# A change to a kernel

A Trainium2 kernel in raw Bass. Each change is traced through the code before it is run; then its result is given, and at the end why.

## The inputs

From the reference program:

~~~python
D_MODEL = 1024
BATCH = 1
SEQ = 256
DEPTH = 4
N_MIXERS = 3
HEAD_DIM = 64
N_HEADS = 12
MIX_WIDTH = N_HEADS * HEAD_DIM
N_MEM = 256
N_MEM_HEADS = 4
MEM_WIDTH = N_MEM_HEADS * HEAD_DIM
ROPE_DIM = HEAD_DIM // 4
ROPE_THETA = 500000.0
POS_OFFSET_RANGE = 8192
IDX_HEADS = 8
IDX_DIM = 64
TOPK_MAX = 256
QBLOCK_A = 64
DIL_PAIRS = ((128, 1), (512, 4), (2048, 16))
B_GROUP_HEADS = 4
B_V_DIM = MIX_WIDTH // B_GROUP_HEADS
MOBA_BLOCK = 256
MOBA_TOPK = 3
QBLOCK_C = 16
D_FF = -(-8 * D_MODEL // (3 * 256)) * 256
ALPHA = (2 * DEPTH) ** 0.25
BETA = (8 * DEPTH) ** -0.25
LN_EPS = 1e-5
WIDTH_A = 3 * MIX_WIDTH + IDX_HEADS * IDX_DIM + IDX_HEADS + IDX_DIM + MEM_WIDTH
WIDTH_BC = 3 * MIX_WIDTH + MEM_WIDTH
DEPTH_2 = 2
CHUNK = 64
D_MIX = D_MODEL
D_RET = D_MIX // 2
D_SB = D_MIX - D_RET
RET_HEADS = 4
RET_HEAD_DIM = D_RET // RET_HEADS
SB_HEADS = 8
SB_HEAD_DIM = D_SB // SB_HEADS
Q_BLOCK = 128
ROPE_BASE = 10000.0
EPS = 1e-6
ADA_SCALE = 0.2
D_IN = sum(SPLIT_SIZES)
def setup_inputs(seed=0):
    out = dict(first_inputs(seed))
    for name, value in second_inputs(seed + 1).items():
        if name != "x":
            out[name + "_2"] = value
    return out
def setup_inputs(seed=0):
    import zlib
    import numpy as np
    out = dict(_drawn_inputs(seed))
    spreads = {}
    factors = {'mem_ln_g': 8.0,
     'mem_ln_b': 8.0,
     'idx_kn_g': 8.0,
     'idx_kn_b': 8.0,
     'norm_g_2': 8.0,
     'b_ada_2': 3.584,
     'final_g_2': 2.796}
    for name, (base, spread) in spreads.items():
        noise = np.random.default_rng([zlib.crc32(name.encode()), seed]).standard_normal(out[name].shape)
        drawn = base * np.exp(spread * noise) if base else spread * noise
        out[name] = __import__('jax').numpy.asarray(drawn.astype(out[name].dtype))
    for name, factor in factors.items():
        out[name] = (out[name] * factor).astype(out[name].dtype)
    return out
~~~

## The kernel

This version passes the check below. Parts that the changes do not touch are left out, as marked.

~~~python
from collections import namedtuple
from contextlib import ExitStack
import numpy as np
import concourse.bass as bass
from concourse import mybir
F32 = mybir.dt.float32
F32R = mybir.dt.float32r
BF16 = mybir.dt.bfloat16
I32 = mybir.dt.int32
ALU = mybir.AluOpType
ACT = mybir.ActivationFunctionType
AX = mybir.AxisListType
P = 128
D = 1024
SEQ = 256
RB = SEQ // P
KC = D // P
KINDS = "ABCA"
LAST = len(KINDS) - 1
HD = 64
# ... lines 21 to 23 left out
MEMW = MEM_H * HD
# ... lines 25 to 31 left out
DIL_V = MIX // DIL_H
# ... lines 33 to 39 left out
RET_H, RET_D = 4, 128
# ... lines 41 to 44 left out
BLK = 512
# ... lines 46 to 50 left out
BESIDE = MEMW + IDX_H + HD
# ... lines 52 to 54 left out
class Signal:
    def __init__(self, sem):
        self.sem, self.count, self.value = sem, 0, {}
    def hit(self, key=None, by=1):
        self.count += by
        if key is not None:
            self.value[key] = self.count
        return self.sem
    def at(self, key):
        return self.sem, self.value.get(key, -1)
    def now(self):
        return self.sem, self.count
class Ring:
# ... lines 68 to 72 left out
    def place(self, use):
        return self.places[use % len(self.places)]
    def sem(self, use):
        return self.sems[use % len(self.places)]
    def free(self, use):
        return self.sem(use), use // len(self.places)
    def out(self, use):
        return self.sem(use), use // len(self.places) + 1
class Issue:
    def __init__(self, engine):
        self.e, self.seen = engine, {}
    def wait_ge(self, sem, value):
        assert value >= 0
        if self.seen.get(sem.num, 0) < value:
            self.e.wait_ge(sem, value)
            self.seen[sem.num] = value
# ... lines 89 to 95 left out
    def wait_ge(self, sem, value):
        pass
Tile = namedtuple("Tile", "name layer cols what k0")
Gemm = namedtuple("Gemm", "tile rb half gen ring use kind part", defaults=(None,))
# ... lines 100 to 110 left out
class Plan:
    def __init__(self, gemm, wide, tr):
        self.gemms, self.wide, self.tr = gemm, wide, tr
        self.steps, self.tiles, self.ending = [], [], []
        self.owed, self.given_back, self.rounded, self.used, self.oldest = RING, 0, 0, {}, 0
        self.last, self.xt_uses, self.xt_last, self.before, self.gens = {}, {}, {}, {}, []
        self.blocks, self.ring_of, self.turns, self.units, self.unit_of = {}, {}, {}, {}, []
        self.row_turns, self.held = {}, False
        self.prob_user, self.ff_turn, self.up_use, self.down_tile = [], {}, {}, {}
# ... lines 120 to 128 left out
    def low(self):
        if self.held:
            return
        for _ in range(self.rounded):
# ... lines 133 to 145 left out
    def xt(self, gen, rb, groups=(0, 1)):
        if gen not in self.gens and gen[0] != "mem":
            self.before[gen] = self.gens[-1] if self.gens else None
            self.gens.append(gen)
        for g in groups:
            use = self.xt_uses[gen, rb, g] = self.tr.take()
            after = self.units[gen[1], rb][-1 if g else (2 if KINDS[gen[1]] == "B" and rb else 1)] if gen[0] == "mix" else None
            self.add("xt", Xt(gen, rb, g, use, after))
    def gemm(self, t, rb, half, gen, ring, use, kind="block", prompt=False, part=None):
        if part == 0:
            self.add("gemm", Gemm(t, rb, half, gen, ring, use, kind, part))
            return
        for r in range(RB) if kind in BOTH else (rb,):
# ... lines 159 to 165 stand in the diff
            self.oldest += 1
    def step_background(self):
        if self.background and next(self.background[0], self) is self:
            self.background.pop(0)
    def beside(self, *generators):
        self.background[:] = [self.abreast(*self.background, *generators)]
    def drain(self):
        while self.background:
            self.step_background()
    def on(self):
        self.step_background()
        self.split()
# ... lines 178 to 181 left out
    def block(self, name, layer, cols, gen, then, what="half", late=None, hooks=None):
        uses = [self.gemms.take() for _ in range(RB)]
        for half in range(2):
            t = self.tile(name, layer, cols, what, 4 * half)
            for rb in range(RB):
                if t == rb == 0:
                    self.gemm(t, rb, half, gen, "gemm", uses[rb], part=0)
                    self.xt(gen, 0, (1,))
                    self.xt(gen, 1, (0,))
                self.gemm(t, rb, half, gen, "gemm", uses[rb], part=1 if t == rb == 0 else None)
# ... lines 192 to 197 left out
                hooks[2 * half + rb]() if hooks else self.on()
    def block_turned(self, name, layer, cols, gen, then):
        uses = [self.gemms.take() for _ in range(2)]
        for half in range(2):
            t = self.tile(name, layer, cols, "half", 4 * half)
            for n in range(2):
                self.gemm(t, n, half, gen, "gemm", uses[n], "turned")
                if half:
                    then(n, uses[n], t)
                self.on()
    def group(self, blocks, gen, after, prompt=False, more=None):
        t = [[self.tile(name, layer, cols, what, 4 * half) for name, layer, cols, what, _ in blocks]
# ... lines 210 to 212 left out
        for rb in range(RB):
            uses = [self.gemms.take() for _ in blocks]
            for half in range(2):
                for n, (*_, then) in enumerate(blocks):
                    self.gemm(t[half][n], rb, half, gen, "gemm", uses[n], prompt=prompt)
# ... lines 218 to 220 left out
            if more:
                uses_more.append(self.wide.take())
                self.gemm(t_more, rb, 0, gen, "wide", uses_more[rb], prompt=prompt)
# ... lines 224 to 226 left out
    def second_half(self, block, gen, uses):
        t = self.tile(*block[:4], 4)
        for rb in range(RB):
            self.gemm(t, rb, 1, gen, "wide", uses[rb])
            block[-1](rb, uses[rb], t, "wide")
            self.on()
    def evacuate(self, where, silu=False, by=("act", "dve")):
        def then(rb, use, tile, ring="gemm"):
# ... lines 235 to 238 left out
    def turn(self, what, layer, rb, chunks, by):
        use = self.tr.take()
        self.turns.setdefault((what, layer), []).append(use)
        self.row_turns.setdefault((what, layer, rb), []).append(use)
        self.add("turn", Turn(what, layer, rb, use, tuple(chunks), by))
# ... lines 244 to 255 left out
    def abreast(*generators):
        left = list(generators)
        while left:
            left = [g for g in left if next(g, left) is not left]
# ... lines 260 to 271 left out
        for rb in range(RB):
# ... lines 273 to 279 left out
    def memory(self):
        self.first_memory_tile = len(self.tiles)
        for pair in PAIRS:
            for part, sort in (("keys", "memory"), ("values", "block")):
                uses = [self.gemms.take() for _ in range(2)]
                for half in range(2):
                    t = self.tile("w_mem_kv", pair, part, "pair", 4 * half)
                    for n in range(2):
# ... lines 288 to 292 left out
                        else:
                            self.on()
# ... lines 295 to 297 left out
    def memory_rows(self, g):
        def then():
            for rb in range(RB):
                self.xt(("mem",), rb, (g,))
            self.on()
        return then
    def ada_tile(self):
        layer, c, half = self.ada_left.pop(0)
        t = self.tile("w_ada_2", layer, c * BLK, "half", 4 * half)
        row = 6 * layer + c
# ... lines 308 to 312 left out
        for row in self.ada_waiting:
# ... lines 314 to 316 left out
    def indexer_rows(self, layer, rb):
# ... lines 318 to 322 left out
        self.turn("qi", layer, rb, range(4), "act")
        yield
        self.turn("ki", layer, rb, range(1), "act")
    def dots(self, layer, rb):
        per = 8 // (rb + 1)
        for g in range(0, IDX_H, per):
            heads = tuple(range(g, g + per))
# ... lines 330 to 339 left out
        for rb in range(RB):
            yield from self.dots(layer, rb)
        yield from self.top_scores(layer)
    def indexer_work(self, layer):
        for rb in range(RB):
            self.add("ki_stats", (layer, rb))
        for rb in range(RB):
            self.add("rope", ("qi", layer, rb))
        yield
        for rb in range(RB):
            self.add("ki_norm", (layer, rb))
        yield
        for rb in range(RB):
            self.turn("qi", layer, rb, range(4), "act")
        yield
        for rb in range(RB):
            self.turn("ki", layer, rb, range(1), "act")
        yield
        for rb in range(RB):
            yield from self.dots(layer, rb)
        yield from self.top_scores(layer)
    def turn_heads(self, layer, what, rb, steps=1):
        self.add("rope", (what, layer, rb))
        for _ in range(steps):
            yield
        self.turn(what, layer, rb, range(0, 4), "act")
        self.turn(what, layer, rb, range(4, 6), "act" if KINDS[layer] == "A" else "dve")
    def turn_both(self, layer, what):
        for rb in range(RB):
            yield from self.turn_heads(layer, what, rb, 2)
    def unit(self, layer, rb, kind, heads):
# ... lines 371 to 378 left out
        job = job._replace(turns=[self.tr.take() for _ in range(0, pieces, 4)])
# ... lines 380 to 385 left out
    def own_units(self, layer, rb):
        if KINDS[layer] == "B":
            per = 1 if rb else 2
            return [self.unit(layer, rb, "dil", tuple(range(h, h + per))) for h in range(0, DIL_H, per)]
        per = 4 if rb else 6
        return [self.unit(layer, rb, "own", tuple(range(h, h + per))) for h in range(0, NH, per)]
    def memory_unit(self, layer, rb):
        return self.unit(layer, rb, "mem", tuple(range(MEM_H)))
# ... lines 394 to 398 left out
        self.add("gain", (key, rb))
        self.add("bias", (key, rb))
    def feed_forward(self, layer):
        gen, out = ("ff", layer), ("ln2", layer)
        acc = [self.wide.take() for _ in range(RB)]
        def gate(step):
            def then(rb, use, tile):
                self.up_use[layer, step, rb] = use
                self.add("gate", Ff(layer, step, rb, use, tile))
            return then
        def turn(step):
            self.ff_turn[layer, step] = self.tr.take()
# ... lines 411 to 416 stand in the diff
        def late():
            self.xt(gen, 1)
        self.group([("w_gate_up", layer, step, "up", gate(step)) for step in range(2)], gen,
                   [[self.split, self.split, late, self.split], [self.split] * 4])
        turn(0)
        for step in range(2, FF_STEPS):
            if step == 2:
                self.add("ada_ones", layer)
            self.block("w_gate_up", layer, step, gen, gate(step), "up")
            self.ada_row()
            if step == 2 and layer == LAST:
                self.add("load_modulation", 0)
            if step == 3 and layer in (1, LAST):
                self.add("norm_rows", layer // 2)
            if step == 9 and layer in (1, LAST):
                self.add("modulation", layer // 2)
# ... lines 433 to 442 stand in the diff
        t = {step: down_tile(step) for step in steps}
        for rb in range(RB):
            for step in steps:
                if rb and step == FF_STEPS - 1 and layer == LAST:
                    down(step, t[step], rb, True, 0)
                    self.xt(("sin", 0), 0, (0,))
                    down(step, t[step], rb, True, 1)
                    self.xt(("sin", 0), 0, (1,))
                    continue
                down(step, t[step], rb, True)
                if rb == 0:
                    self.split()
                    if step == FF_STEPS - 3:
                        turn(FF_STEPS - 1)
                elif layer == LAST:
                    self.last_downs(step)
                elif step < FF_STEPS - 1:
# ... lines 460 to 462 left out
            for h in range(2):
                self.add("residual", Residual(out, rb, h, t[FF_STEPS - 1], "wide", acc[rb], h == 1))
# ... lines 465 to 467 left out
            elif rb:
# ... lines 469 to 486 left out
    def first_layer(self, layer):
        kind, gen, a, mix = KINDS[layer], ("in", layer), KINDS[:layer].count("A"), ("mix", layer)
        w_in = {"A": "w_in_a", "B": "w_in_b", "C": "w_in_c"}[kind]
        at = a if kind == "A" else 0
# ... lines 491 to 501 left out
        def queries(rb):
            def then():
                self.beside(self.turn_heads(layer, "q", rb))
                self.on()
# ... lines 506 to 509 left out
        def beside(hooks):
            uses = [self.gemms.take() for _ in range(RB)]
            for half in range(2):
                t = self.tile(w_in, at, None, "beside", 4 * half)
                for rb in range(RB):
                    self.gemm(t, rb, half, gen, "gemm", uses[rb], "beside")
# ... lines 516 to 518 left out
        def first_columns(more):
            halves = [self.tile(w_in, at, 3 * MIX, "half", 4 * half) for half in range(2)]
# ... lines 521 to 523 left out
            for rb in range(RB):
                use, use_ki = self.gemms.take(), self.gemms.take()
                uses_more.append(self.wide.take())
                for half in range(2):
                    self.gemm(halves[half], rb, half, gen, "gemm", use, prompt=True)
                    if half:
                        qi[-1](rb, use, halves[half])
                    self.on()
                self.gemm(t[0], rb, 0, gen, "gemm", use_ki, "beside", prompt=True)
                self.split()
                self.gemm(t[1], rb, 1, gen, "gemm", use_ki, "beside", prompt=True)
# ... lines 535 to 541 left out
                self.on()
                self.gemm(t_more, rb, 0, gen, "wide", uses_more[rb], prompt=True)
                self.step_background() if rb else self.on()
# ... lines 545 to 598 left out
        kind, mix = KINDS[layer], ("mix", layer)
# ... lines 600 to 625 left out
                self.gemm(tiles[half], n, half, gen, "gemm", use, sort)
# ... lines 627 to 655 left out
                job = Residual(key, rb, h, tile, "gemm", use, True)
# ... lines 657 to 728 left out
        for step in ((0,), (0, 1), (0, 1), (2, 1), (2, 3, 0), (1, 2, 3), (2, 3), (3,)):
# ... lines 730 to 736 left out
        for _ in range(steps):
# ... lines 738 to 743 left out
    def second_layer(self, layer):
        gen, mix = ("sin", layer), ("sout", layer)
# ... lines 746 to 764 left out
        def rows():
# ... lines 766 to 770 left out
        first = [rotations(0), rows] if layer == 0 else [rows_rotations, self.on]
# ... lines 772 to 800 left out
                late.append(Gated(layer, rb, h, tile, "gemm", use))
# ... lines 802 to 809 left out
        def first():
# ... lines 811 to 834 left out
        self.group([("w_out_2", layer, h * BLK, "half", sums(h)) for h in range(2)], mix,
                   [[self.split, self.split, first, second], [self.split, turned, third, last]], True)
# ... lines 837 to 844 left out
        for layer in range(len(KINDS)):
            self.first_layer(layer)
        for layer in range(DEPTH_2):
# ... lines 848 to 851 left out
    def number(self):
        self.places = [t for t, tile in enumerate(self.tiles) if tile.name != "w_ada_2"]
        self.place = {t: g for g, t in enumerate(self.places)}
        steps, highs, lows, done = [], iter(self.places), iter(self.places), 0
        for what, job in self.steps:
# ... lines 857 to 861 left out
            elif what == "low":
# ... lines 863 to 869 left out
def products(e, dst, a_hi, a_lo, b_hi, b_lo, first, last):
    e.matmul(dst, a_hi, b_hi, start=first, stop=False)
    e.matmul(dst, a_hi, b_lo, start=False, stop=False)
    return e.matmul(dst, a_lo, b_hi, start=False, stop=last)
def head_cols(t, h, s0, n):
    p0 = HD * (h % 2)
    return t[p0:p0 + HD, h // 2, s0:s0 + n]
# ... lines 877 to 884 left out
def accumulate(e, pieces, work, nk):
    banks = [pieces[n][0] for n, *_ in work]
    for i, (n, left, right, cols) in enumerate(work):
        dst = pieces[n][1] if cols is None else pieces[n][1][:, nk - cols:nk]
        m = e.matmul(dst, left, right, start=banks[i] not in banks[:i], stop=banks[i] not in banks[i + 1:])
# ... lines 890 to 892 left out
def place_left(engine, K, where):
    plan = K.plan
    if where[:2] == ("proj", 0) and where[2] > 1:
        for layer in range(1, len(KINDS)):
# ... lines 897 to 899 left out
    if where[0] == "proj2":
        part, layer = where[2], where[1]
        if part in (6, 7):
            for use in plan.turns["rq" if part == 6 else "rk", layer]:
                engine.wait_ge(*K.turned.at(use))
        elif part == 3:
# ... lines 906 to 908 left out
    if where[0] == "sq" and where[1] == 0:
        engine.wait_ge(*K.multiplied.at((plan.down_tile[LAST, FF_STEPS - 1], 1)))
def tensor_program(pe, K):
    e, plan, psum = pe.e, K.plan, K.psum
    def xt(j):
        stage, rb, g = j.gen[0], j.rb, j.g
        pe.wait_ge(*K.tr.free(j.use))
# ... lines 916 to 919 left out
        elif stage in ("in", "ff"):
            pe.wait_ge(*K.biased.at((("ln1", j.gen[1]) if stage == "ff" else ("ln2", j.gen[1] - 1), rb, g)))
            src = K.x[:, rb, :]
        elif stage == "mem":
            pe.wait_ge(*K.biased.at(("mem", rb, g)))
            src = K.mem_rows[:, rb, :]
        elif stage == "mix":
            pe.wait_ge(*K.tr.out(j.after.out))
            src = K.mixed[:, rb, :]
        elif stage == "sin":
            pe.wait_ge(*K.modulated.at((j.gen[1], rb, g)))
            src = K.rows2[:, rb, :]
        else:
            pe.wait_ge(*(K.sb_gated.at((j.gen[1], rb)) if g else K.ret_gated.at((j.gen[1], rb))))
            src = K.rows2[:, rb, :]
        for c in range(4):
            m = e.transpose(psum[:, K.tr.place(j.use), c * P:c * P + P], src[:, (4 * g + c) * P:(4 * g + c + 1) * P],
                            K.ident[:, :])
        m.then_inc(K.turned.hit(j.use), 1)
    def idle(count):
# ... lines 940 to 950 stand in the diff
            pe.wait_ge(*K.tr.out(plan.ff_turn[j.gen[1], j.half]))
            parts = (0, 1) if j.part is None else (j.part,)
            for h, c in ((h, c) for h in range(2) for c in parts):
                left = [v[:, c, rb * P:rb * P + P] for v in (K.ht_hi[j.half % 4], K.ht_lo[j.half % 4])]
                w = c * D + h * BLK
                m = products(e, psum[:, K.wide.place(j.use) + h, :], left[0], left[1], hi[:, w:w + BLK],
                             lo[:, w:w + BLK], first and c == 0, last and c == 1)
                if last and h == 0 and c == 1:
                    m.then_inc(K.multiplied.hit((j.tile, rb, 0)), 1)
        else:
            ring = K.gemms if j.ring == "gemm" else K.wide
            bank, half = ring.place(j.use), j.half
            w = {"beside": BESIDE, "queries": SEQ}.get(j.kind, BLK)
            if half == 0:
                pe.wait_ge(*ring.free(j.use))
            rows_hi, rows_lo = (K.mt_hi, K.mt_lo) if j.gen[0] == "mem" else (K.xt_hi, K.xt_lo)
            turned = j.kind in ("turned", "memory", "queries") or (j.kind, rb) == ("tail", 1)
            for r in range(RB) if j.kind in BOTH else (rb,):
                pe.wait_ge(*K.tr.out(plan.xt_uses[j.gen, r, half]))
            for k in range(4) if j.part is None else range(2 * j.part, 2 * j.part + 2):
                if j.tile < len(PIECES):
                    pe.wait_ge(*K.taken.at((j.tile, k * PIECES[j.tile] // 4)))
                kk = 4 * half + k
                at = (kk if j.kind == "queries" else k) * w
                first, last = kk == 0, kk == KC - 1
                if j.kind in BOTH:
                    for n in range(2):
                        dst, c = psum[:, bank, n * SEQ:n * SEQ + SEQ], at + rb * SEQ
                        cols = slice(c + n * P, c + n * P + P) if turned else slice(c, c + SEQ)
                        rows = slice(None) if turned else slice(n * P, n * P + P)
                        x_hi, x_lo, w_hi, w_lo = rows_hi[:, kk, rows], rows_lo[:, kk, rows], hi[:, cols], lo[:, cols]
                        both = (w_hi, w_lo, x_hi, x_lo) if turned else (x_hi, x_lo, w_hi, w_lo)
                        m = products(e, dst, *both, first and n == 0, last and n == 1)
                else:
                    left = [v[:, kk, rb * P:rb * P + P] for v in (rows_hi, rows_lo)]
                    m = products(e, psum[:, bank, 0:w], left[0], left[1], hi[:, at:at + w], lo[:, at:at + w], first, last)
        if j.part != 0:
            m.then_inc(K.multiplied.hit((j.tile, rb)), 1)
    def turn(j):
        rb, layer = j.rb, j.layer
        pe.wait_ge(*K.tr.free(j.use))
        if j.what in ("q", "k", "qi"):
            pe.wait_ge(*K.roped.at((j.what, layer, rb)))
        elif j.what == "ki":
# ... lines 995 to 998 left out
        for n, c in enumerate(j.chunks):
            m = e.transpose(psum[:, K.tr.place(j.use), n * P:n * P + P], src[:, c * P:c * P + P], K.ident[:, :])
        m.then_inc(K.turned.hit(j.use), 1)
    def dots(j):
        nk = (j.rb + 1) * P
        for what, rb in [("qi", j.rb)] + [("ki", rb) for rb in range(j.rb + 1)]:
            for use in plan.row_turns[what, j.layer, rb]:
                pe.wait_ge(*K.tr.out(use))
        pe.wait_ge(*K.wide.free(j.wide))
        m = accumulate(e, score_pieces(K, j.wide, len(j.heads), nk, False), [
            (n, head_cols(K.qit, h, j.rb * P, P), K.kit[HD * (h % 2):HD * (h % 2) + HD, 0:nk], None)
            for n, h in enumerate(j.heads)], nk)
        m.then_inc(K.scored.hit(j.wide), 1)
    def scores(j):
        rb, nk = j.rb, unit_keys(j)
# ... lines 1014 to 1016 left out
        pe.wait_ge(*K.wide.free(j.wide))
        pe.wait_ge(*K.ld_masks.at(0))
        if j.kind == "mem":
# ... lines 1020 to 1024 left out
            work = [(n, head_cols(K.qmt, h, rb * P, P), head_cols(K.mkt, h, 0, SEQ), None) for n, h in enumerate(j.heads)]
            bias = []
        elif j.kind == "dil":
            work = [(n * DIL + g, head_cols(K.qt, g * DIL_H + h, rb * P, P), head_cols(K.kt, g * DIL_H + h, 0, nk), None)
                    for n, h in enumerate(j.heads) for g in range(DIL)]
            bias = [K.m_pair[g] if rb else K.m_pair[g][:, P:2 * P] for _ in j.heads for g in range(DIL)]
        else:
            work = [(n, head_cols(K.qt, h, rb * P, P), head_cols(K.kt, h, 0, nk), None) for n, h in enumerate(j.heads)]
# ... lines 1033 to 1036 left out
        work += [(n, K.identb, b, b.shape[1]) for n, b in enumerate(bias)]
# ... lines 1038 to 1040 left out
    def turn_prob(j):
        nk, slot = unit_keys(j), j.prob % 2
        pieces = [(n, kb) for n in range(len(j.heads)) for kb in range(nk // P)]
        for g, use in enumerate(j.turns):
            pe.wait_ge(*K.tr.free(use))
# ... lines 1046 to 1049 left out
            for i, (n, kb) in enumerate(pieces[4 * g:4 * g + 4]):
# ... lines 1051 to 1053 left out
    def weigh(j):
        nk, slot, to = unit_keys(j), j.prob % 2, K.tr.place(j.out)
        pe.wait_ge(*K.tr.free(j.out))
        for use in j.turns:
            pe.wait_ge(*K.tr.out(use))
        for n, h in enumerate(j.heads):
            for kb in range(nk // P):
                if j.kind == "mem":
                    c0, w, rows = MEMW + h * HD, HD, K.kv
                else:
                    w, rows = DIL_V if j.kind == "dil" else HD, K.proj
# ... lines 1065 to 1070 left out
                if j.kind == "own" and c0 >= 4 * BLK:
                    right = K.last_values(j.layer, kb)[:, c0 - 4 * BLK:c0 - 4 * BLK + w]
                else:
                    right = rows[:, kb, c0:c0 + w]
# ... lines 1075 to 1077 left out
    def turn_h(j):
        layer, step = j
        use = plan.ff_turn[j]
        pe.wait_ge(*K.tr.free(use))
        for rb in range(RB):
# ... lines 1083 to 1088 left out
    def ada(j):
        pe.wait_ge(*K.tr.free(j.use))
# ... lines 1091 to 1094 left out
    def ret_scores(j):
        h, b = j.h, K.wide.place(j.wide)
        for use in plan.turns["rq", j.layer] + plan.turns["rk", j.layer]:
            pe.wait_ge(*K.tr.out(use))
        pe.wait_ge(*K.wide.free(j.wide))
# ... lines 1100 to 1102 left out
    def ret_weigh(j):
        h, s, to = j.h, K.ret_s[j.h % 2], K.tr.place(j.out)
        pe.wait_ge(*K.tr.free(j.out))
# ... lines 1106 to 1113 left out
    def sb_scores(j):
# ... lines 1115 to 1117 left out
        pe.wait_ge(*K.wide.free(j.wide))
# ... lines 1119 to 1123 left out
    def sb_later(j):
# ... lines 1125 to 1128 left out
        on = dict(start=False, skip_group_check=True)
# ... lines 1130 to 1137 left out
    def sb_weigh(j):
        to, weight = K.tr.place(j.out), K.sb_weight[j.pair % 2]
        pe.wait_ge(*K.tr.free(j.out))
# ... lines 1141 to 1157 left out
def scalar_program(act, K):
    e, plan, psum = act.e, K.plan, K.psum
    e.dma_start(K.ident[:, :], K.T["ident"]).then_inc(K.ld_ident.hit(0, 16), 16)
    for n in range(1, 2 * RB):
        rb, cols = n // 2, slice(n % 2 * BLK, n % 2 * BLK + BLK)
        e.dma_start(K.x[:, rb, cols], K.T["x"][rb * P:rb * P + P, cols]).then_inc(K.ld_x[n].hit(0, 16), 16)
    def high(t):
# ... lines 1165 to 1171 left out
        if g >= RING:
            act.wait_ge(*K.multiplied.at((plan.places[g - RING], plan.last[plan.places[g - RING]])))
        w = K.width(t)
        e.activation(K.w_hi[:, g % RING, 0:w], K.w_raw[:, r, 0:w], ACT.Copy).then_inc(K.high.hit(t), 1)
    def xt(j):
        hi = K.mt_hi if j.gen[0] == "mem" else K.xt_hi
        before = plan.before.get(j.gen)
        if before:
            act.wait_ge(*K.multiplied.at(plan.xt_last[before, j.rb]))
# ... lines 1181 to 1191 left out
    def evac(j):
        if j.by != "act":
            return
        act.wait_ge(*K.multiplied.at((j.tile, j.rb)))
# ... lines 1196 to 1200 left out
        layer, rb, use, tile = j
# ... lines 1202 to 1204 left out
    def turn(j):
# ... lines 1206 to 1211 left out
        e.activation(K.turn_to(j), v, ACT.Copy, scale=K.turn_scale(j.what)).then_inc(K.tr.sem(j.use), 1)
# ... lines 1213 to 1249 left out
        for g, use in enumerate(j.turns):
# ... lines 1251 to 1256 left out
    def gate(j):
        act.wait_ge(*K.multiplied.at((j.tile, j.rb)))
# ... lines 1259 to 1262 left out
    def turn_h(j):
        layer, step = j
        use = plan.ff_turn[j]
        if step > 3:
            act.wait_ge(*K.multiplied.at((plan.down_tile[layer, step - 4], 1)))
# ... lines 1268 to 1276 left out
        layer, rb = j
# ... lines 1278 to 1315 left out
    def final_halves(_):
# ... lines 1317 to 1321 left out
        e.dma_start(K.out[P:SEQ, BLK:D], K.last_rows[:, BLK:D]).then_inc(K.stored.hit(1, 16), 16)
# ... lines 1323 to 1331 left out
def vector_program(v, K):
    e, plan, psum = v.e, K.plan, K.psum
# ... lines 1334 to 1347 left out
    def ada_sum(t):
        r, tile = t % RAW, plan.tiles[t]
        acc = K.ada_acc[tile.cols // BLK % 2]
# ... lines 1351 to 1365 left out
    def xt(j):
        hi, lo = (K.mt_hi, K.mt_lo) if j.gen[0] == "mem" else (K.xt_hi, K.xt_lo)
        at = (slice(None), slice(4 * j.g, 4 * j.g + 4), slice(j.rb * P, j.rb * P + P))
# ... lines 1369 to 1371 left out
    def rope_tables(_):
# ... lines 1373 to 1383 left out
        for rb in range(RB):
            e.tensor_scalar(K.ang[:, rb, :], K.inv[:, :], K.pos[:, rb:rb + 1], None,
                            ALU.mult).then_inc(K.stepped.hit(), 1)
        ang, turn, cos = K.ang[:, :, :], K.turns[:, :, :], K.rope_c[:, :, :]
        v.wait_ge(*K.stepped.now())
        e.tensor_scalar(turn, ang, float(1.0 / two_pi), magic, ALU.mult, ALU.add).then_inc(K.stepped.hit(), 1)
        v.wait_ge(*K.stepped.now())
        e.tensor_scalar(turn, turn, magic, None, ALU.subtract).then_inc(K.stepped.hit(), 1)
        for part in parts:
# ... lines 1393 to 1398 left out
        e.tensor_scalar(turn, cos, pi, -two_pi, ALU.is_gt, ALU.mult).then_inc(K.stepped.hit(), 1)
        v.wait_ge(*K.stepped.now())
        e.tensor_tensor(cos, cos, turn, ALU.add).then_inc(K.stepped.hit(), 1)
# ... lines 1402 to 1416 left out
    def residual(j):
        row, source = K.x[:, j.rb, halves[j.h]], K.gemms if j.ring == "gemm" else K.wide
        bank = source.place(j.use) + (j.h if j.key[0] == "ln2" else 0)
        v.wait_ge(*K.multiplied.at((j.tile, j.rb) if j.key[0] == "ln1" or j.h else (j.tile, j.rb, 0)))
# ... lines 1421 to 1431 left out
        key, rb = j
        aggregate(rb, 2, 0, key)
    def gain(j):
        key, rb = j
        at = int(key == "mem")
        rows = K.mem_rows if key == "mem" else K.x
# ... lines 1438 to 1443 left out
    def bias(j):
        key, rb = j
        at = int(key == "mem")
        rows = K.mem_rows if key == "mem" else K.x
# ... lines 1448 to 1455 left out
    def evac(j):
        if j.by != "dve":
            return
        v.wait_ge(*K.multiplied.at((j.tile, j.rb)))
# ... lines 1460 to 1467 left out
        both = rows[:, :, 0:2 * half].rearrange("p h (n d) -> p h n d", d=half)
# ... lines 1469 to 1476 left out
    def rope(j):
        what, layer, rb = j
# ... lines 1479 to 1484 left out
        rows = K.turn_source(what, rb, layer)[:, 0:heads * HD].rearrange("p (h d) -> p h d", d=HD)
        rotary(rows, heads, ROPE_HALF, K.rope_c[:, rb, :], K.rope_s[:, rb, :],
               [K.rope_t[:, k, 0:2 * heads * ROPE_HALF] for k in range(2)], K.roped, j)
    def turn(j):
# ... lines 1489 to 1494 left out
    def evac_ki(j):
        layer, rb, use, tile = j
        bank, rows = psum[:, K.gemms.place(use), MEMW:BESIDE], K.idx[:, rb, :]
        v.wait_ge(*K.multiplied.at((tile, rb)))
        e.tensor_scalar(rows[:, IDX_W:IDX_W + IDX_H], bank[:, 0:IDX_H], float((IDX_H * HD) ** -0.5), None,
                        ALU.mult).then_inc(K.stepped.hit(), 1)
        e.tensor_copy(rows[:, IDX_W + IDX_H:IDX_W + IDX_H + HD],
                      bank[:, IDX_H:IDX_H + HD]).then_inc(K.keys_out.hit((layer, rb)), 1)
    def ki_stats(j):
        layer, rb = j
        v.wait_ge(*K.keys_out.at((layer, rb)))
        e.bn_stats(K.stats[:, rb, 0, :], K.idx[:, rb, IDX_W + IDX_H:IDX_W + IDX_H + HD]).then_inc(K.stepped.hit(), 1)
        aggregate(rb, 1, 0, ("ki", layer))
    def ki_norm(j):
        layer, rb = j
        a, at = KINDS[:layer].count("A"), IDX_W + IDX_H
# ... lines 1511 to 1524 left out
    def dots(j):
        rb, nk = j.rb, (j.rb + 1) * P
        v.wait_ge(*K.ld_causal.at(0))
        v.wait_ge(*K.wide.out(j.wide))
        for n, h in enumerate(j.heads):
            at = n % 2 * BLK + n // 2 * nk
            acc = K.score[:, rb, 0:nk] if h else K.causal[:, (1 - rb) * P:(1 - rb) * P + nk]
# ... lines 1532 to 1539 left out
        layer, n = j
        at = [K.score[:, rb, 0:(rb + 1) * P] for rb in range(RB)]
        v.wait_ge(*K.dots_added.now())
        v.wait_ge(*K.stepped.now())
        for rb in range(RB):
            e.max(K.top8[:, rb, :], at[rb]).then_inc(K.topped[rb].hit(), 1)
        for rb in range(RB):
# ... lines 1547 to 1550 left out
        for rb in range(RB):
# ... lines 1552 to 1582 left out
        for g, use in enumerate(j.turns):
# ... lines 1584 to 1601 left out
    def gate(j):
        bank = psum[:, K.gemms.place(j.use), :]
        v.wait_ge(*K.silu_done.at((j.layer, j.step, j.rb)))
        if j.step > 1:
            v.wait_ge(*K.turned.at(plan.ff_turn[j.layer, j.step - 2]))
        e.tensor_tensor(K.ff_h[j.step % 2][:, j.rb, :], K.ff_silu[j.step % 2][:, j.rb, :], bank[:, FF_STEP:BLK],
                        ALU.mult).then_inc(K.gemms.sem(j.use), 1)
    def turn_h(j):
        use, at = plan.ff_turn[j], j[1] % 4
        v.wait_ge(*K.ht_high.at(j))
        e.tensor_tensor(K.ht_lo[at], psum[:, K.tr.place(use), :].rearrange("p (c s) -> p c s", s=SEQ),
                        K.ht_hi[at].bitcast(F32), ALU.subtract).then_inc(K.tr.sem(use), 1)
# ... lines 1614 to 1625 left out
        bank = K.tr.place(j.use)
# ... lines 1627 to 1631 left out
        for row in range(6 * layer, 6 * layer + 6):
# ... lines 1633 to 1638 left out
        layer, rb = j
# ... lines 1640 to 1643 left out
        layer, rb = j
# ... lines 1645 to 1653 left out
    def rotate(j):
        layer, c, rb = j
# ... lines 1656 to 1659 left out
        rows = K.part2(c)[:, rb, :].rearrange("p (h d) -> p h d", d=RET_D)
# ... lines 1661 to 1671 left out
    def ret_norm(j):
        h, rows = j.h, K.rows2[:, :, j.h * P:j.h * P + P]
        v.wait_ge(*K.tr.out(j.out))
        v.wait_ge(*K.stepped.now())
        for rb in range(RB):
            e.bn_stats(K.stats[:, rb, h, :], rows[:, rb, :]).then_inc(K.stepped.hit(), 1)
        v.wait_ge(*K.stepped.now())
        for rb in range(RB):
            e.bn_aggr(K.agg[:, rb, h, :], K.stats[:, rb, h, :]).then_inc(K.stepped.hit(), 1)
        v.wait_ge(*K.stepped.now())
        for rb in range(RB):
# ... lines 1683 to 1686 left out
        for rb in range(RB):
# ... lines 1688 to 1690 left out
        layer, rb = j
# ... lines 1692 to 1722 left out
        layer, rb = j
        row = K.rows2[:, rb, 512:1024]
# ... lines 1725 to 1728 left out
    def add_gated(j):
        source = K.gemms if j.ring == "gemm" else K.wide
        t = K.tmp2[:, (2 * j.h + j.rb) * BLK:(2 * j.h + j.rb) * BLK + BLK]
        row = K.x[:, j.rb, halves[j.h]]
        v.wait_ge(*K.ld_gate.at(j.layer))
        v.wait_ge(*K.multiplied.at((j.tile, j.rb)))
# ... lines 1735 to 1767 left out
def gpsimd_program(pool, K):
    e, plan, T = pool.e, K.plan, K.T
    def rows(vec):
        return vec.partition_broadcast(P)
    e.dma_start(K.pos_i[:, :], T["positions"]).then_inc(K.ld_pos.hit(0, 16), 16)
    e.dma_start(K.inv[:, :], rows(T["inv_freq"])).then_inc(K.ld_inv.hit(0, 16), 16)
    pool.wait_ge(*K.raw[0].at(3))
    for rb in range(RB):
        e.dma_start(K.mem_rows[:, rb, :], T["mem"][rb * P:rb * P + P, :]).then_inc(K.ld_mem[rb].hit(0, 16), 16)
    def small(_):
        for a in range(KINDS.count("A")):
            e.dma_start(K.kn_par[:, 2 * a, :], rows(T["idx_kn_g"][a])).then_inc(K.ld_kn[2 * a].hit(0, 16), 16)
            e.dma_start(K.kn_par[:, 2 * a + 1, :], rows(T["idx_kn_b"][a])).then_inc(K.ld_kn[2 * a + 1].hit(0, 16), 16)
# ... lines 1781 to 1783 left out
    def load_norm(key):
# ... lines 1785 to 1789 left out
        e.dma_start(K.par[:, 0:D], rows(g)).then_inc(K.ld_gain.hit(key, 16), 16)
        e.dma_start(K.par[:, D:2 * D], rows(b)).then_inc(K.ld_bias.hit(key, 16), 16)
# ... lines 1792 to 1816 left out
        for rb in range(RB):
# ... lines 1818 to 1830 left out
        row = 6 * layer + 2
# ... lines 1832 to 1853 left out
    def load_final(_):
        pool.wait_ge(*K.modulated.at((DEPTH_2 - 1, 1, 1)))
        e.dma_start(K.shift_row(1), rows(T["final_g_2"])).then_inc(K.ld_final.hit(0, 16), 16)
# ... lines 1857 to 1880 left out
class Kernel:
    def __init__(self, nc, ctx, T, out):
        self.T, self.out = T, out
        def sb(name, shape, dt=F32):
            return ctx.enter_context(nc.sbuf_tensor(name, shape, dt))
        def semaphore(name):
            return ctx.enter_context(nc.semaphore(name))
        def signal(name):
            s = Signal(semaphore(name))
            self.signals.append(s)
            return s
# ... lines 1892 to 1898 left out
        with ExitStack() as scope:
            scope.enter_context(nc.sbuf_tensor("below_memt", [P, 4096], F32))
            self.mt_hi = scope.enter_context(nc.sbuf_tensor("memt_high", [P, KC, SEQ], F32R))
            self.mt_lo = scope.enter_context(nc.sbuf_tensor("memt_low", [P, KC, SEQ], F32R))
        with ExitStack() as scope:
            scope.enter_context(nc.sbuf_tensor("below_ht", [P, 2048], F32))
            ht_hi = scope.enter_context(nc.sbuf_tensor("ht_high", [P, 4, 2, SEQ], F32R))
            ht_lo = scope.enter_context(nc.sbuf_tensor("ht_low", [P, 4, 2, SEQ], F32R))
        self.ht_hi, self.ht_lo = [[t[:, n, :, :] for n in range(4)] for t in (ht_hi, ht_lo)]
        with ExitStack() as scope:
            scope.enter_context(nc.sbuf_tensor("below_ada", [P, 12288], F32))
# ... lines 1910 to 1912 left out
        with ExitStack() as scope:
            scope.enter_context(nc.sbuf_tensor("below_keep_high", [P, 2048], F32))
            keep_hi = scope.enter_context(nc.sbuf_tensor("keep_high", [P, 2, 2, 384], F32R))
        with ExitStack() as scope:
            scope.enter_context(nc.sbuf_tensor("below_keep_low", [P, 8704], F32))
# ... lines 1918 to 1922 left out
        self.par = sb("norm_params", [P, 2 * D])
        self.proj = arena[:, 0:5120].rearrange("p (r c) -> p r c", r=RB)
        self.mixed = self.proj[:, :, 0:D]
# ... lines 1926 to 1958 left out
        self.kn_par = sb("idx_norm_params", [P, 4, HD])
# ... lines 1960 to 1979 left out
        self.shift_rows, self.gate_row = [arena[:, 7168:8192], self.par[:, 0:D]], self.par[:, D:2 * D]
# ... lines 1981 to 1993 left out
        self.psum = ctx.enter_context(nc.psum_tensor("psum", [P, 8, BLK], F32))
        self.gemms = Ring([semaphore(f"product_{n}_out") for n in range(2)], (0, 1))
        self.wide = Ring([semaphore(f"wide_{n}_out") for n in range(2)], (2, 4))
        self.tr = Ring([semaphore(f"turn_{n}_out") for n in range(2)], (6, 7))
        self.first_raw = [[signal(f"first_raw_{t}_{n}") for n in range(count)] for t, count in enumerate(PIECES)]
        self.zeroed, self.keys_out = signal("zeroed"), signal("keys_out")
        self.raw = [signal(f"w_raw_{n}") for n in range(RAW)]
        self.high, self.taken, self.multiplied = signal("w_high"), signal("w_taken"), signal("multiplied")
        self.turned, self.xt_high, self.scored = signal("turned"), signal("xt_high"), signal("scored")
        self.ld_x = [signal(f"ld_x{n}") for n in range(2 * RB)]
        self.ld_mem = [signal(f"ld_mem{rb}") for rb in range(RB)]
        self.ld_kn = [signal(f"ld_kn{n}") for n in range(4)]
        self.ld_gain, self.ld_bias, self.ld_kv = signal("ld_gain"), signal("ld_bias"), signal("ld_kv")
        self.parked = {layer: signal(f"parked_{layer}") for layer in range(1, len(KINDS))}
        self.ld_ident, self.ld_pos, self.ld_inv = signal("ld_ident"), signal("ld_pos"), signal("ld_inv")
        self.ld_causal, self.ld_masks, self.ld_c = signal("ld_causal"), signal("ld_masks"), signal("ld_c")
        self.ld_ada, self.ld_decay, self.ld_ret = signal("ld_ada"), signal("ld_decay"), signal("ld_ret")
        self.ld_tri, self.ld_strict, self.ld_strict_b = signal("ld_tri"), signal("ld_strict"), signal("ld_strict_b")
        self.ld_gain2, self.ld_final, self.stored = signal("ld_gain2"), signal("ld_final"), signal("stored")
        self.half_neg_set, self.angles, self.rope_ready = signal("half_neg"), signal("angles"), signal("rope_ready")
        self.cond_silu = signal("cond_silu")
        self.summed, self.ada_added = signal("ada_summed"), signal("ada_added")
        self.ada_high_made, self.ada_low_made = signal("ada_high"), signal("ada_low")
        self.stepped, self.variance = signal("vector_step"), signal("variance")
        self.inverse_root, self.gained, self.biased = signal("inverse_root"), signal("gained"), signal("biased")
        self.roped, self.rotated, self.ki_doubled = signal("roped"), signal("rotated"), signal("ki_doubled")
        self.dots_added, self.chosen = signal("dots_added"), signal("chosen")
        self.topped = [signal(f"topped_{rb}") for rb in range(RB)]
        self.found_max, self.inverted, self.joined = signal("found_max"), signal("inverted"), signal("joined")
        self.silu_done, self.ht_high = signal("silu_done"), signal("ht_high")
        self.ld_scale, self.ld_norm_g, self.ld_shift = signal("ld_scale"), signal("ld_norm_g"), signal("ld_shift")
        self.ld_gate, self.modulation_made = signal("ld_gate"), signal("modulation_made")
        self.norm_rows_set = signal("norm_rows_set")
        self.mods_stored = [signal(f"mods_stored_{layer}") for layer in range(DEPTH_2)]
        self.squared, self.modulated = signal("squared"), signal("modulated")
        self.ret_gated, self.sb_gated, self.gated = signal("ret_gated"), signal("sb_gated"), signal("gated")
        self.softened, self.kept, self.later_added = signal("softened"), signal("kept"), signal("later_added")
        self.keep_high, self.keep_low, self.tri_made = signal("keep_high"), signal("keep_low"), signal("tri_made")
        self.finished, self.finished_last, self.last_gained = signal("finished"), signal("finished_last"), signal("last_gained")
        self.stored_half = signal("stored_half")
        self.plan = Plan(self.gemms, self.wide, self.tr)
    def width(self, t):
        return KC // 2 * BESIDE if self.plan.tiles[t].what == "beside" else TW
    def part2(self, c):
        return self.parts[c]
    def kv_made(self, layer):
        return self.kv_later[layer - 1] if layer else self.kv
    def kv_ready(self, layer):
        pair = next(pair for pair in PAIRS if layer in pair)
        return [self.made(("keys", pair), pair.index(layer))] + [self.made(("values", pair), rb) for rb in range(RB)]
    def last_values(self, layer, rb):
        if layer == 0:
            return (self.zeros32, self.ret_s[1][:, 0:MEMW])[rb]
        return self.proj[:, rb, 4 * BLK:3 * MIX]
# ... lines 2048 to 2066 left out
        bank = self.psum[:, self.ring(j.ring).place(j.use), :]
# ... lines 2068 to 2070 left out
    def evac_scale(self, where, rb):
        if where[0] == "sq":
            return SB_D ** -0.5
        return HD ** -0.5 if where[0] == "qm" or where[0] == "tail" and rb else 1.0
    def halved(self, t, whole=False):
        return self.taken.at(t if t >= len(PIECES) else (t, PIECES[t] - 1 if whole else 0))
    def piece_cols(self, t):
        w = TW // PIECES[t]
        return [slice(n * w, n * w + w) for n in range(PIECES[t])]
    def ring(self, name):
        return self.gemms if name == "gemm" else self.wide
    def made(self, where, n):
        return self.ring(self.plan.ring_of.get(where, "gemm")).out(self.plan.blocks[where, n])
    def turn_source(self, what, rb, layer):
        if what in ("qi", "ki"):
            return self.idx[:, rb, 0:IDX_W] if what == "qi" else self.idx[:, rb, IDX_W + IDX_H:IDX_W + IDX_H + 2 * HD]
# ... lines 2087 to 2090 left out
    def turn_to(self, j):
        cols = slice(j.rb * P, j.rb * P + P)
# ... lines 2093 to 2096 left out
    def turn_scale(self, what):
        return HD ** -0.5 if what == "q" else 1.0
    def unit_pieces(self, j):
        return unit_keys(j) // P * len(j.heads)
def stack_kernel(nc, T, out):
    with ExitStack() as ctx:
        K = Kernel(nc, ctx, T, out)
# ... lines 2104 to 2110 left out
        def _(e):
            sync_program(Issue(e), K)
        @block.tensor
        def _(e):
            tensor_program(Issue(e), K)
        @block.scalar
        def _(e):
            scalar_program(Issue(e), K)
        @block.vector
        def _(e):
            vector_program(Issue(e), K)
        @block.gpsimd
        def _(e):
# ... lines 2124 to 2126 left out
def pack_weights(order, inputs):
# ... lines 2128 to 2131 left out
    for n, (name, layer, cols, what, k0) in enumerate(order):
        m = inputs[name][layer[0] if what == "pair" else layer]
        r = slice(k0 * P, k0 * P + 4 * P)
        if what == "half" and isinstance(cols, tuple):
# ... lines 2136 to 2139 left out
        elif what == "half":
            own = m[r, cols:cols + BLK]
        elif what == "pair":
            c0 = MEMW if cols == "values" else 0
            own = np.concatenate([inputs[name][n][r, c0:c0 + MEMW] for n in layer], axis=1)
        elif what == "beside":
            c0 = 3 * MIX + IDX_W
            own = np.concatenate([m[r, 4 * BLK:3 * MIX], m[r, c0:c0 + IDX_H + HD]], axis=1)
        elif what == "queries":
            own = m[:, m.shape[1] - MEMW:]
        elif what == "up":
# ... lines 2151 to 2163 left out
        same = (q - s) % dil == 0
# ... lines 2165 to 2171 left out
    half = RET_D // 2
# ... lines 2173 to 2211 left out
~~~

## The check

Each version is built for the chip and then run in the instruction-level simulator with its race detector on. The run must end, and the outputs must be finite and agree with the reference within bounds. A version can fail by a data race, a semaphore race, a deadlock, NaN or inf, wrong values, a read of memory that it has not written, or a refusal by the build. The simulator fills memory that was never written with NaN and refuses most reads of bytes that still belong to an earlier tile. The race detector takes semaphore waits and drains, with what follows from them, as order. Queue order serves between TensorE's matmuls and transposes, except in the row-tile case below; on another engine it does not order a compute instruction's write after an earlier compute instruction's read, whatever the distance. It also counts as data races, when nothing orders them, two engines on one PSUM bank and 32-partition quadrant, reads included; two matmuls from different row tiles of one tiling mode into one bank and quadrant; and two Pool instructions in which different Q7 cores both read or both write the same 16 partitions, the cores being counted from each operand's start partition. A wait on an engine's compute instruction covers its earlier compute instructions. Most reads of SBUF or PSUM bytes last written under another tensor's name are refused, padding included.

## Change 1, to the kernel above

~~~diff
--- before.py
+++ after.py
@@ -159,7 +159,7 @@
             self.xt_last[gen, r] = t, rb
         self.last[t] = rb
         self.add("gemm", Gemm(t, rb, half, gen, ring, use, kind, part))
-        self.used[t] = self.used.get(t, 0) + 1
+        self.used[t] = self.used.get(t, 0) + (RB if kind == "down_both" else 1)
         while self.used.get(self.oldest) == RB or self.oldest < t and self.tiles[self.oldest].name == "w_ada_2":
             back = self.tiles[self.oldest].name != "w_ada_2"
             self.given_back, self.owed = self.given_back + (back and not prompt), self.owed + (back and prompt)
@@ -411,6 +411,11 @@
             self.add("turn_h", (layer, step))
         def down(step, t, rb, prompt=False, part=None):
             self.gemm(t, rb, step, ("h", layer), "wide", acc[rb], "down", prompt, part)
+        def down_both(step):
+            t = down_tile(step)
+            self.gemm(t, RB - 1, step, ("h", layer), "wide", tuple(acc), "down_both")
+            for _ in range(RB):
+                self.on()
         def down_tile(step):
             t = self.down_tile[layer, step] = self.tile("w_down", layer, step, "down", 0)
             return t
@@ -433,10 +438,7 @@
             turn(step - 1)
             if step < FF_STEPS - 1:
                 if step > 2:
-                    t = down_tile(step - 3)
-                    for rb in range(RB):
-                        down(step - 3, t, rb)
-                        self.on()
+                    down_both(step - 3)
                 if 2 < step < 9:
                     self.ada_tile()
         steps = range(FF_STEPS - 4, FF_STEPS)
@@ -940,11 +942,28 @@
         pe.wait_ge(*K.zeroed.at(0))
         for _ in range(count):
             e.matmul(psum[:, K.wide.place(0), :], K.zeros[:, 0:P], K.zeros[:, :], start=True, stop=True)
+    def down_both(j, hi, lo):
+        first = j.half == 0
+        if first:
+            for use in j.use:
+                pe.wait_ge(*K.wide.free(use))
+        pe.wait_ge(*K.tr.out(plan.ff_turn[j.gen[1], j.half]))
+        rows = (slice(0, HD), slice(HD, P))
+        for c in range(2):
+            for n, (left, right) in enumerate(((K.ht_hi, hi), (K.ht_hi, lo), (K.ht_lo, hi))):
+                for turn, h in ((0, 0), (0, 1), (1, 0), (1, 1)):
+                    for at in range(2):
+                        r, w = (turn + at) % 2, c * D + h * BLK
+                        m = e.matmul(psum[:, K.wide.place(j.use[r]) + h, :], left[j.half % 4][rows[at], c, r * P:r * P + P],
+                                     right[rows[at], w:w + BLK], start=first and c == n == turn == 0, stop=False)
+        return m
     def gemm(j):
         s, rb = plan.place[j.tile] % RING, j.rb
         hi, lo = K.w_hi[:, s, :], K.w_lo[:, s, :]
         pe.wait_ge(*K.halved(j.tile))
-        if j.kind == "down":
+        if j.kind == "down_both":
+            m = down_both(j, hi, lo)
+        elif j.kind == "down":
             first, last = j.half == 0, j.half == FF_STEPS - 1
             if first:
                 pe.wait_ge(*K.wide.free(j.use))
~~~

### Trace

1. The diff, hunk by hunk.
 - `Plan.gemm`: `self.used[t]` grows by `RB` (2) for kind `"down_both"`, else by 1. It touches the give-back count of weight slots.
 - `feed_forward`, new `down_both(step)`: takes one down tile, records one `Gemm` with `rb = RB - 1`, `use = tuple(acc)`, then calls `self.on()` twice.
 - `feed_forward`, the step loop: two `down` calls and two `on()` calls become `down_both(step - 3)`.
 - `tensor_program`, new `down_both(j, hi, lo)`: 64-row matmuls from `K.ht_hi`/`K.ht_lo` and the weight slot into the `wide` banks of both row blocks.
 - `tensor_program.gemm`: dispatches on the new kind. The shared tail hits `K.multiplied` at `(j.tile, rb)`.

2. Slot accounting. Previously each down tile added 1 twice. Now it adds 2 once, so `self.used.get(self.oldest) == RB` is met after one gemm. Could `used` overshoot RB and stall `oldest`? Each early down tile appears in only one call, so it goes 0 to 2 exactly. `self.last[t] = rb` is 1, as it was after the second old call. `high` waits on `K.multiplied.at((place, plan.last[place]))`, that is `(t, 1)`, which the new tail hits. This closes.

3. Trips of the planner. `D_FF = -(-8192 // 768) * 256 = 11 * 256 = 2816`, so at 256 columns per step there are 11 steps, which agrees with `range(FF_STEPS - 4, FF_STEPS)` picking up 7 to 10. In the loop, `step > 2` and `step < FF_STEPS - 1` give steps 3 to 9, hence `down_both(0)` to `down_both(6)`. Steps 7 to 10 keep `down` with K=128. No step is lost or doubled.

4. Who waits on `(tile, 0)` for an early down tile? `turn_h` on the scalar engine waits at `(plan.down_tile[layer, step - 4], 1)`. The printed `residual` waits use `t[FF_STEPS - 1]`, which is still made by `down`. The `sq` wait uses `(plan.down_tile[LAST, FF_STEPS - 1], 1)`. No printed wait asks for the missing key 0. `Signal.at` would return -1 and trip the assert if one did; none seen does.

5. Waits inside the new program. For `j.half == 0` both accumulators are awaited: `for use in j.use: pe.wait_ge(*K.wide.free(use))`. Formerly the two were awaited in turn. The earlier users of banks 2 to 5 were issued before these steps under both orders, since `acc` was taken at the head of `feed_forward`; joining the two waits places no new producer behind them. `pe.wait_ge(*K.tr.out(plan.ff_turn[j.gen[1], j.half]))` covers the reads of `ht_hi` and `ht_lo`. `K.halved(j.tile)` covers the weights. No cycle shows.

6. Operand legality. `left[j.half % 4]` is a [128, 2, 256] view; `[rows[at], c, r * P:r * P + P]` gives [64, 128]. The right operand is [64, 512] at the same start partition, 0 or 64. The output is [128, 512] fp32, exactly one 2 KiB bank. `head_cols` already uses 64-partition operands at 0 and 64. The contraction rows match on both sides, so legality closes on shapes.

7. Arithmetic. For r = 0: turn 0, at 0 gives rows 0 to 63; turn 1, at 1 gives rows 64 to 127. For r = 1: turn 0, at 1 gives rows 64 to 127; turn 1, at 0 gives rows 0 to 63. Each (r, h, c) gets both halves of all three products hi·hi, hi·lo, lo·hi. The sums are complete.

8. Start flags. `start=first and c == n == turn == 0` is true for four matmuls at half 0: (h0, at0) bank 2, (h0, at1) bank 4, (h1, at0) bank 3, (h1, at1) bank 5, with `wide` places 2 and 4 (or the two swapped, by use parity). Each bank is cleared once, by the first matmul issued there. In issue order the values would be right.

9. Row tiles against banks. One pass with c = 0, n = 0, taking `acc` as banks 2/3 and 4/5:
 - #0 rows 0 to 63, bank 2; #1 rows 64 to 127, bank 4
 - #2 rows 0 to 63, bank 3; #3 rows 64 to 127, bank 5
 - #4 rows 0 to 63, bank 4; #5 rows 64 to 127, bank 2
 - #6 rows 0 to 63, bank 5; #7 rows 64 to 127, bank 3
 
 Each adjacent pair goes to different banks, which looks like the purpose of the rotation. Does it also separate different row tiles on one bank? #0 writes bank 2 from the lower row tile and #5 writes bank 2 from the upper one. #1 and #4 do the same on bank 4. All outputs span 128 partitions, so all four quadrants are shared.

10. What orders #0 before #5? Between them stand only matmuls. There is no `pe.wait_ge` after the two waits at the head, no semaphore increment inside the loops, and no drain; the only `then_inc` is on the final `m`. The check states that queue order does not serve across row tiles of one tiling mode that write one bank and quadrant. The Trainium skill's PSUM page says different row tiles may not access one bank at the same time, that software must synchronise them, and that two such writes raise a collision on one bank and quadrant. The TensorE page also reports that matmuls start and finish in program order, but finishing order does not stop concurrent row tiles from overlapping in time, and the check does not accept that order across such row tiles. The rotation sets distance but no order.

11. Could the tiling-mode clause excuse it? Both operands have 64 rows and 128 columns of weights, so #0 and #5 are of one tiling mode at row positions 0 and 64. The clause applies exactly. By contrast, `dots` reads scores at `n % 2 * BLK + n // 2 * nk`, which puts even and odd heads, that is the two row tiles, in different banks. The new code gives up that separation.

12. Later passes repeat it: with n = 1 the lower tile returns to bank 2 right after #5 and #7, again unordered. Waits between successive calls do not help, because the conflict lies within a single call.

13. Weighing. Accounting, waits, shapes and sums close. The conflict in steps 9 and 10 occurs on every schedule, in the first `down_both(0)` of layer 0, before any output exists. The forecast is a data race: two TensorE row tiles writing one PSUM bank and quadrant with nothing between them.

Verdict before the run: it fails with a data race (chance of passing: 5 in 100).

### Result

The version failed with a data race.

~~~text
PsumBankConflict: PSUM bank conflict (core 0): PE WRITE(psum) and the earlier PE WRITE(psum) both use PSUM bank 4, partitions 0-31, and nothing orders them: the earlier instruction is PE instruction #1213 and engine PE is only synchronized with PE instructions through #1155. PSUM collision: two Tensor Engine matmuls from different row tiles (stationary operands at SBUF partitions 64 and 0, tiling mode 64x128) write the same PSUM bank quadrant (partitions 0-127 and 0-127) without ordering. The PE array runs different row tiles of one tiling mode concurrently; on trn2 this is NRT error 1004 (PSUM_COLLISION) at 4 or more fp32 columns per matmul and silently wrong sums at 1-2 columns.
Prior Instruction I-1955 :  PE Matmult out=[dt.float32@psum_set+2048:[[4096, 128], [1, 512]]] in=[dt.float32r@w_high_set+661504:[[10240, 64], [1, 512]], dt.float32r@ht_high_set+131200:[[2048, 64], [1, 128]]] start_tensor_calc=True stop_tensor_calc=False tile_size=(64, 128) tile_position=(64, 0) 
Current Instruction I-1958 :  PE Matmult out=[dt.float32@psum_set+2048:[[4096, 128], [1, 512]]] in=[dt.float32r@w_high_set+6144:[[10240, 64], [1, 512]], dt.float32r@ht_high_set+128:[[2048, 64], [1, 128]]] start_tensor_calc=False stop_tensor_calc=False tile_size=(64, 128) tile_position=(0, 0) 
~~~

## Trying a fix

Steps 9 and 10 found it: I-1955 at tile_position (64, 0) and I-1958 at (0, 0) are #1 and #4, both on PSUM bank 4. Each change of `turn` needs a completion wait; keeping the row tiles' banks across calls avoids a second one.

~~~diff
--- before.py
+++ after.py
@@ -950,8 +950,12 @@
         pe.wait_ge(*K.tr.out(plan.ff_turn[j.gen[1], j.half]))
         rows = (slice(0, HD), slice(HD, P))
-        for c in range(2):
-            for n, (left, right) in enumerate(((K.ht_hi, hi), (K.ht_hi, lo), (K.ht_lo, hi))):
-                for turn, h in ((0, 0), (0, 1), (1, 0), (1, 1)):
-                    for at in range(2):
+        turns = (j.half % 2, 1 - j.half % 2)
+        for turn in turns:
+            if turn == turns[1]:
+                m.then_inc(K.multiplied.hit(), 1)
+                pe.wait_ge(*K.multiplied.now())
+            for c in range(2):
+                for n, (left, right) in enumerate(((K.ht_hi, hi), (K.ht_hi, lo), (K.ht_lo, hi))):
+                    for h, at in ((0, 0), (0, 1), (1, 0), (1, 1)):
                         r, w = (turn + at) % 2, c * D + h * BLK
                         m = e.matmul(psum[:, K.wide.place(j.use[r]) + h, :], left[j.half % 4][rows[at], c, r * P:r * P + P],
~~~

Within a turn each row tile keeps its own banks. The wait covers all earlier matmuls before the banks are exchanged, and alternating by step parity lets the next call begin as the last one ended. Step 0 begins with turn 0, so each bank still starts once. The extra unkeyed increments shift later `multiplied` values, which keyed waits follow. The left-out two-pass bookkeeping of signals and the move to full-height `down` matmuls are the remaining risks, both with printed precedent. Chance of passing: 88 in 100.

The patched version passed the check.

The pass confirms that the completion wait at the turn change, with the alternating turn order, ends the conflict; the patched version was not run on a chip. The alternation was not tested alone. The patch cures the fault and keeps the paired row tiles; it gives up overlap across the exchange, where TensorE waits for everything issued before it. The forecast's two-pass bookkeeping was a guess at left-out lines.

## Why change 1 failed

The check's rule decides: queue order does not serve across row tiles of one tiling mode that write one bank and quadrant. The PSUM page leaves it to software to synchronise two row tiles on one bank. The earlier `down` used all 128 rows in every `products` call, so there was a single row tile.

A chip is likely to report an error too: the PSUM page gives error 1004 as measured at 4 or more fp32 columns, and these write 512.

The trace in hindsight. Steps 9 and 10 decided it: the list of eight matmuls and the absence of any wait among them. Step 9's "#1 and #4 do the same on bank 4" is the reported pair. Step 10 argued from #0 and #5, which would come one matmul later.

Step 12 is false in "returns to bank 2 right after #5 and #7": the next write there is #8, directly after #7 but three after #5. The conflict it describes still holds.

The first result confirms the assumed places, with row block 1 at bank 4, and the tiling mode of step 11. Step 4 rested on printed waits only; the patched version still records no key 0 for the early down tiles, and its pass bears the step out. `score_pieces`, behind step 11's comparison, is left out.

To carry over. When matmuls use different row tiles of one tiling mode, as the two 64-row halves of a K=128 matmul do, list every write by row tile and bank. Wherever one row tile follows another, in either direction, into one bank and quadrant, require a wait or drain that orders the earlier write before the later one; alternating banks between neighbours does not order them.
